# A change to a kernel

A Trainium2 kernel in raw Bass. Each change is traced through the code before it is run; then its result is given, and at the end why.

## The inputs

From the reference program:

~~~python
D_MODEL = 1024
BATCH = 1
SEQ = 512
DEPTH = 1
HEAD_DIM = 64
H_NSA = 4
H_DIL = 6
H_SB = 6
DIL_PAIRS = ((128, 1), (512, 4), (2048, 16))
N_DIL_GROUPS = len(DIL_PAIRS)
H_PER_DIL = H_DIL // N_DIL_GROUPS
CMP_LEN = 32
CMP_STRIDE = 16
CMP_HIDDEN = 128
SEL_BLOCK = 64
SEL_TOPK = 16
WIN_NSA = 512
Q_BLOCK = 128
D_FF = 4 * D_MODEL
N_SOFTMAX_HEADS = H_NSA + H_DIL
RMS_EPS = 1e-6
NEG_INF = -1e30
FORCE_BONUS = 1e4
NSA_Q_W = H_NSA * HEAD_DIM
NSA_KV_W = 6 * HEAD_DIM
NSA_GATE_W = 3 * H_NSA
DIL_W = 3 * H_DIL * HEAD_DIM
SB_W = 3 * H_SB * HEAD_DIM
D_PROJ = NSA_Q_W + NSA_KV_W + NSA_GATE_W + DIL_W + SB_W
PROJ_SPLITS = (NSA_Q_W, NSA_Q_W + NSA_KV_W, NSA_Q_W + NSA_KV_W + NSA_GATE_W,
               NSA_Q_W + NSA_KV_W + NSA_GATE_W + DIL_W)
D_CAT = (H_NSA + H_PER_DIL + H_SB) * HEAD_DIM
DEPTH_2 = 2
CHUNK = 64
N_MIXERS = 2
RWKV_HEAD = 64
RWKV_HEADS = D_MODEL // RWKV_HEAD
DECAY_LORA = 64
AAA_LORA = 64
MV_LORA = 32
GATE_LORA = 160
GN_EPS = 64e-5
CONV_WIDTH = 31
def setup_inputs(seed=0):
    out = dict(first_inputs(seed))
    for name, value in second_inputs(seed + 1).items():
        if name != "x":
            out[name + "_2"] = value
    return out
def setup_inputs(seed=0):
    import zlib
    import numpy as np
    out = dict(_drawn_inputs(seed))
    spreads = {}
    factors = {'norm_mix': 3.493,
     'qk_gain_nsa': 8.0,
     'qk_gain_dil': 8.0,
     'cmp_pe': 2.995,
     'mem_norm_g_2': 8.0,
     'norm_xattn_g_2': 8.0,
     'rwkv_w1_2': 3.434,
     'rwkv_w2_2': 3.43,
     'rwkv_ln_g_2': 3.316,
     'rwkv_ln_b_2': 8.0,
     'conv_b_in_2': 7.59,
     'conv_dw_b_2': 4.285,
     'conv_ln_g_2': 2.875,
     'conv_ln_b_2': 8.0,
     'conv_b_out_2': 5.16}
    for name, (base, spread) in spreads.items():
        noise = np.random.default_rng([zlib.crc32(name.encode()), seed]).standard_normal(out[name].shape)
        drawn = base * np.exp(spread * noise) if base else spread * noise
        out[name] = jnp.asarray(drawn.astype(out[name].dtype))
    for name, factor in factors.items():
        out[name] = (out[name] * factor).astype(out[name].dtype)
    return out
~~~

## The kernel

This version passes the check below. Parts that the changes do not touch are left out, as marked.

~~~python
from contextlib import ExitStack
import numpy as np
import concourse.bass as bass
from concourse import mybir
F32 = mybir.dt.float32
F32R = mybir.dt.float32r
ACT = mybir.ActivationFunctionType
ALU = mybir.AluOpType
AX = mybir.AxisListType
P = 128
T = 512
D = 1024
KD = D // P
HD = 64
NB = T // P
MEM = 256
RING = 4
# ... lines 18 to 41 left out
N_VEC = _at
# ... lines 43 to 54 left out
class Signal:
    def __init__(self, nc, name):
        self.sem = nc.alloc_semaphore(name)
        self.base = 0
    def __call__(self, n):
        return self.base + n
class Mark:
    def __init__(self, signal):
        self.sem, self.base = signal.sem, signal.base
    def __call__(self, n):
        return self.base + n
class Arena:
    def __init__(self, k, start):
        self.k, self.at = k, start
    def tile(self, name, *shape, dtype=F32):
        self.k.tiles += 1
        t = self.k.nc.alloc_sbuf_tensor_at(f"{name}_{self.k.tiles}", [P, *shape], dtype, offset=self.at)
        self.at += 4 * int(np.prod(shape))
        return t
    def split(self, name, *shape):
        return Halves(self.tile(f"{name}_hi", *shape, dtype=F32R), self.tile(f"{name}_lo", *shape, dtype=F32R))
class Core:
    def __init__(self, nc):
        self.nc = nc
        self.signals, self.spare = {}, []
        self.tiles = 0
        self.chunk = 0
        self.first = self.limit = 0
    def tile(self, name, shape, dtype):
        self.tiles += 1
        return self.nc.sbuf_tensor(f"{name}_{self.tiles}", shape, dtype)
# ... lines 86 to 91 left out
    def marks(self, *names):
        self.sig(*names)
        out = [Mark(self.signals[n]) for n in names]
        return out if len(out) > 1 else out[0]
    def advance(self, count, *names):
        for n in names:
            self.signals[n].base += count
# ... lines 99 to 104 left out
    def vec(self, name, i):
        c = VEC[name] + i
        return self.vecs[:, c:c + 1]
    def cst(self, name, w):
        return self.consts[:, CST[name]:CST[name] + w]
class Split:
    def __init__(self, stack, k, name, *shape):
        self.hi = stack.enter_context(k.tile(f"{name}_hi", [P, *shape], F32R))
        self.lo = stack.enter_context(k.tile(f"{name}_lo", [P, *shape], F32R))
class Halves:
    def __init__(self, hi, lo):
        self.hi, self.lo = hi, lo
def as_float(t):
    return t.bitcast(F32)
class Start:
    EPS = [1e-6, 64e-6, 64e-5, 1e-5, 1.0]
    def __init__(self, k, a, hs, st):
        self.k, self.a, self.hs = k, a, hs
# ... lines 123 to 134 stand in the diff
        k.bias = {value: k.eps[:, n:n + 1] for n, value in enumerate(self.EPS)}
    def sync(self, sp):
        k = self.k
        for m in range(KD):
            sp.dma_start(k.x[:, m, :], self.a["x"][:, m, :]).then_inc(self.landed[m].sem, 16)
            if m % 2:
                n = m // 2
                sp.dma_start(k.raw[:, n, :], k.wall[k.first + n]).then_inc(self.slots[n].sem, 16)
    def tensor(self, pe):
# ... lines 144 to 159 stand in the diff
                act.activation(k.w.hi[:, n, :], k.raw[:, n, :], ACT.Copy).then_inc(self.hi.sem, 1)
        act.wait_ge(self.consts.sem, self.consts(16))
# ... lines 162 to 168 stand in the diff
        v.memset(k.negones[:, :], -1.0).then_inc(self.made.sem, 1)
        for n, value in enumerate(self.EPS):
            v.memset(k.eps[:, n:n + 1], value).then_inc(self.made.sem, 1)
# ... lines 172 to 195 stand in the diff
                g.tensor_copy(k.squares[:, :], self.sq[:, 0, :]).then_inc(ac.sem, 1)
            else:
                g.wait_ge(ac.sem, ac(m))
                g.tensor_tensor(k.squares[:, :], k.squares[:, :], self.sq[:, m % 2, :], ALU.add).then_inc(ac.sem, 1)
def open_ring(k, arena, n_chunks):
    rests = Arena(k, arena.at)
    k.raw, k.w = arena.tile("raw", RING, 1024), Halves(arena.tile("w_hi", RING, 1024, dtype=F32R), None)
    k.w.lo = rests.tile("w_lo", RING, 1024, dtype=F32R)
    k.lead = RING
    k.first, k.limit = k.chunk, k.chunk + n_chunks
def close_ring(k):
# ... lines 207 to 224 left out
class Linear:
    def __init__(self, k, m_tiles, kt, src, act=None, vector=None, pool=None, width=T, feed=None, unroll=False,
                 norm=False, bank=0, ready=None, prev=None, fill=None, release=False, middle=None, packed=False):
        self.k, self.kt, self.src, self.act, self.evict, self.pool = k, kt, src, act, vector, pool
        self.width, self.feed, self.norm, self.bank, self.ready, self.unroll = width, feed, norm, bank, ready, unroll
        self.prev, self.fill, self.middle = prev, fill, middle
        self.released = k.marks("inputs_released") if release else None
        if release:
            k.advance(kt - 1, "inputs_released")
        self.m_tiles = m_tiles
        self.marks = k.marks("chunk_used", "bank_free", "weights_hi", "weights_lo", "fed")
        self.norm_marks = k.marks("summed", "root", "inverse", "squares_added")
        self.per, self.packed = -(-kt // 8), packed
        self.n_groups, N = m_tiles // 4, m_tiles * kt // 8 if packed else m_tiles * self.per
        assert not packed or (unroll and m_tiles * kt % 8 == 0)
        self.chunk, self.c0 = k.chunk, k.chunk - k.first
        self.n_split = min(N, k.limit - k.chunk - AHEAD)
        self.lead = k.lead
        self.n_load = min(N, k.limit - k.chunk - self.lead)
        self.ending = self.n_split < N
        self.raw, self.w, self.slots = k.raw, k.w, k.slots()
        k.chunk += N
        k.advance(N, "chunk_used", "weights_hi", "weights_lo")
        k.advance(m_tiles, "bank_free")
        self.summed = k.marks("tile_summed")
        if packed:
            k.advance(sum(1 for m in range(m_tiles) if (m + 1) * kt % 8), "tile_summed")
        if norm:
            k.advance(1, "summed", "root", "inverse")
        if feed is not None:
            k.advance(kt, "fed")
    def sync(self, sp):
        used, free, hi_r, lo_r, fed = self.marks
        lead = self.lead
        def load(i, j):
            if lead == RING:
                sp.wait_ge(used.sem, used(i * RING + (j + 1)))
            else:
                sp.wait_ge(lo_r.sem, lo_r(i * RING + (j + 1 + AHEAD)))
# ... lines 264 to 274 left out
    def tensor(self, pe):
        k, src, kt, per, width = self.k, self.src, self.kt, self.per, self.width
        used, free, hi_r, lo_r, fed = self.marks
        summed, root, inverse, added = self.norm_marks
        other = 4 - self.bank
        def packed_tile(m):
            for q in range(kt):
                n, place = divmod(m * kt + q, 8)
                if place == 0 or q == 0:
                    pe.wait_ge(lo_r.sem, lo_r(n + 1))
# ... lines 285 to 287 left out
                hi, lo = self.w.hi[:, w[0], w[1]], self.w.lo[:, w[0], w[1]]
# ... lines 289 to 296 left out
        def sums(out, n, q, c, first, last):
            t = 8 * c + q
            w = ((self.c0 + n) % RING, slice(q * P, (q + 1) * P))
            hi, lo = self.w.hi[:, w[0], w[1]], self.w.lo[:, w[0], w[1]]
# ... lines 301 to 305 left out
        if self.prev is not None:
            pe.wait_ge(free.sem, free(RING - self.prev))
        if self.packed:
            for m in range(self.m_tiles):
                if not (m < 4 and self.prev is not None):
                    pe.wait_ge(free.sem, free(m + 1))
# ... lines 312 to 314 left out
        for i in range(self.n_groups) if by_tile else passes(
# ... lines 316 to 318 left out
            if first_group and self.feed is not None:
                assert per == 1
                for q in range(kt):
                    pe.wait_ge(fed.sem, fed(q + 1))
                    for j in range(4):
                        if q == 0:
                            pe.wait_ge(lo_r.sem, lo_r(j + 1))
                            pe.wait_ge(free.sem, free(j + 1))
# ... lines 327 to 330 left out
            for j in range(4):
                if not (first_group and self.prev is not None):
                    pe.wait_ge(free.sem, free(i * 4 + (j + 1)))
                for c in range(per):
                    n = j * per + c
                    pe.wait_ge(lo_r.sem, lo_r(i * (4 * per) + (n + 1)))
# ... lines 337 to 369 left out
    def scalar(self, e):
        k, per = self.k, self.per
        used, free, hi_r, lo_r, fed = self.marks
# ... lines 373 to 375 left out
        def step(i, n):
# ... lines 377 to 380 left out
            e.activation(self.w.hi[:, s, :], self.raw[:, s, :], ACT.Copy).then_inc(hi_r.sem, 1)
# ... lines 382 to 397 left out
    def gpsimd(self, e):
        k, per = self.k, self.per
        used, free, hi_r, lo_r, fed = self.marks
        def step(i, n):
            s = (self.c0 + n + AHEAD) % RING
            e.wait_ge(hi_r.sem, hi_r(i * (4 * per) + (n + 1 + AHEAD)))
            e.tensor_tensor(self.w.lo[:, s, :], self.raw[:, s, :], as_float(self.w.hi[:, s, :]), ALU.subtract
                            ).then_inc(lo_r.sem, 1)
# ... lines 406 to 457 left out
def copy_out(k, out, scale=1.0, width=T):
    used, free = k.marks("chunk_used", "bank_free")
    def act(e, i, j):
        e.wait_ge(used.sem, used(i * 4 + (j + 1)))
# ... lines 462 to 480 stand in the diff
            stage.wait_summed(e, m)
        else:
            e.wait_ge(used.sem, used((m + 1) * per))
        if bias is None:
            ins = e.tensor_tensor(k.x[:, m, :], k.x[:, m, :], k.ps[:, bank + j, :], ALU.add)
        else:
            ins = e.scalar_tensor_tensor(k.x[:, m, :], k.x[:, m, :], k.vec(bias, m), k.ps[:, bank + j, :], ALU.add, ALU.add)
# ... lines 488 to 497 stand in the diff
            rest(e, m)
    def act(e, i, j):
        m = 4 * i + j
        if m == 0 and early is not None:
            early(e)
        e.wait_ge(free.sem, free(m + 1 + RING))
        if m >= 2:
            e.wait_ge(ac.sem, ac(m - 1))
# ... lines 506 to 513 stand in the diff
        e.wait_ge(sq.sem, sq(m + 1))
        if m == 0:
            e.tensor_copy(k.squares[:, :], sqt[:, 0, :]).then_inc(ac.sem, 1)
        else:
            e.wait_ge(ac.sem, ac(m))
            e.tensor_tensor(k.squares[:, :], k.squares[:, :], sqt[:, m % 2, :], ALU.add).then_inc(ac.sem, 1)
    stage = Linear(k, KD, kt, src, vector=vector, act=act if squares else None, pool=pool if squares else None, unroll=True,
                   feed=feed, bank=bank, ready=ready, prev=prev, packed=packed, fill=fill)
# ... lines 522 to 528 stand in the diff
    H = 6
    FIRST = 6
    START = (0, 128, 384, 768)
    TILES = [T_SV, T_SV + 1, T_SV + 2, T_SQ, T_SK, T_SQ + 1, T_SK + 1, T_SQ + 2, T_SK + 2] + list(range(T_SQ))
    def __init__(self, k, a, st, pr, vt, gates, cat, hs, pieces):
        self.k, self.a, self.pr, self.vt, self.gates, self.cat, self.h = k, a, pr, vt, gates, cat, pieces
        self.sticks = [(h, kb) for h in range(self.H) for kb in (3, 2, 1, 0)]
        tile = lambda name, *shape: st.enter_context(k.tile(name, [P, *shape], F32))
        self.sp, self.at, self.gw, self.valid = tile("sb_sp", 2, 1280), tile("sb_at", 2, 1280), tile("gates_w", KD, 12), \
            tile("valid", 1)
        self.used, self.free, self.inverse = k.marks("chunk_used", "bank_free", "inverse")
        self.s = {n: k.marks(n) for n in (
            "gate_w_loaded", "normed", "gate_sums", "gates_made", "gates_masked", "transposed", "transposed_out",
            "z_ready", "softplus_steps", "softplus_log", "softplus_raw", "softplus_ready", "log_weights", "weights_raw",
            "weights_ready", "sb_out", "sb_out_taken", "sb_out_hi")}
        n = len(self.sticks)
        for names, count in ((("gate_w_loaded",), 32), (("normed", "gate_sums"), KD), (("gates_made", "gates_masked"), 1),
                             (("transposed", "transposed_out"), 3),
                             (("z_ready", "softplus_log", "softplus_raw", "softplus_ready", "log_weights", "weights_raw",
                               "weights_ready"), n), (("softplus_steps",), 2 * n), (("sb_out", "sb_out_taken", "sb_out_hi"), self.H)):
            k.advance(count, *names)
    def linear(self, hs, ready):
        return Linear(self.k, N_PROJ, KD, hs, act=self.in_scalar, vector=self.in_vector, pool=self.in_pool,
# ... lines 552 to 593 left out
    def in_vector(self, v, i, j):
# ... lines 595 to 597 left out
        if T_SQ <= self.TILES[t] < T_SK:
            v.scalar_tensor_tensor(out, k.ps[:, j, :], 0.125, k.root[:, :], ALU.mult, ALU.mult).then_inc(self.free.sem, 1)
        else:
            v.tensor_tensor(out, k.ps[:, j, :], k.root[:, :], ALU.mult).then_inc(self.free.sem, 1)
# ... lines 602 to 630 left out
    def turn(self, pe, i):
        pe.wait_ge(self.free.sem, self.free(i + 1 + RING))
# ... lines 633 to 642 left out
        self.done(v.scalar_tensor_tensor(self.h[:, m % 2, :], self.k.x[:, m, :], self.k.vec("norm_mix", m), self.k.root[:, :],
                                         ALU.mult, ALU.mult), "normed")
# ... lines 645 to 661 left out
    def z(self, pe, u):
# ... lines 663 to 672 left out
        if u % 4 == 0:
            pe.wait_ge(self.free.sem, self.free(self.TILES.index(T_SK + h // 2) + 1 + RING))
# ... lines 675 to 723 left out
    def rest(self, v, h):
        o = slice(64 * (h % 2), 64 * (h % 2) + 64)
        self.wait(v, "sb_out_hi", h + 1)
        self.done(v.tensor_tensor(self.cat.lo[o, 3 + h // 2, :], self.k.ps[o, 4, :], as_float(self.cat.hi[o, 3 + h // 2, :]),
                                  ALU.subtract), "sb_out_taken")
# ... lines 729 to 744 left out
def prepare_mixers(k, a, pr, vt, far, kc, vc):
# ... lines 746 to 750 left out
    ld, raw_r, hs, ge, ht, hc, out_r, c1, c2, c3, c4, c5 = k.sig(
# ... lines 752 to 754 left out
    with k.tile("hn_sq", [P, 4, T], F32) as sq, k.tile("hn_rt", [P, 2, T], F32) as rt, \
# ... lines 756 to 758 left out
         k.tile("ck", [P, 4, 32], F32) as tmp, k.nc.Block() as block:
# ... lines 760 to 768 left out
        def _(pe):
# ... lines 770 to 785 left out
            for j in range(32):
                for c in range(2):
# ... lines 788 to 790 left out
                    if j == 31:
                        mm.then_inc(hs.sem, 1)
# ... lines 793 to 819 left out
        def _(act):
# ... lines 821 to 838 left out
            act.activation(tmp[:, 1, 0:N_CMP], k.ps[:, 1, 0:N_CMP], ACT.Square).then_inc(c1.sem, 1)
# ... lines 840 to 843 left out
        def _(v):
# ... lines 845 to 852 left out
            for t in range(n):
# ... lines 854 to 856 left out
                if t == 7:
                    v.wait_ge(c1.sem, c1(1))
                    v.wait_ge(out_r.sem, out_r(2))
                    v.tensor_copy(tmp[:, 0, 0:N_CMP], k.ps[:, 1, 0:N_CMP]).then_inc(c5.sem, 1)
                    v.tensor_copy(vc[0:N_CMP, :], k.ps[0:N_CMP, 2, 0:64]).then_inc(c5.sem, 1)
            v.wait_ge(c3.sem, c3(1))
            v.reciprocal(tmp[:, 3, 0:N_CMP], tmp[:, 2, 0:N_CMP]).then_inc(c4.sem, 1)
# ... lines 864 to 870 left out
def softmax_mixers(k, pr, vt, gates, dist, dist_cmp, kc, vc, cat):
# ... lines 872 to 884 left out
    with k.tile("sm_p", [P, U - 4, T - P], F32) as p_even, k.tile("sm_pc", [P, 2, 4, 32], F32) as p_cmp, \
         k.tile("sm_st", [P, 2, 6, 32], F32) as st, nc.Block() as block:
        pt = vt[:, :, 4:7, :]
        NM, L, W, E, NMM, EL = range(6)
# ... lines 889 to 957 left out
        def _(v):
# ... lines 959 to 995 left out
            def sums(qb, i):
                v.wait_ge(oh.sem, oh(3 * qb + i + 1))
                v.tensor_tensor(cat.lo[:, i, qb * P:(qb + 1) * P], k.ps[:, 6 + (3 * qb + i) % 2, 0:P],
                                as_float(cat.hi[:, i, qb * P:(qb + 1) * P]), ALU.subtract).then_inc(oe.sem, 1)
# ... lines 1000 to 1025 left out
        def _(act):
# ... lines 1027 to 1031 left out
            def merged(qb):
                act.wait_ge(sm.sem, sm(5 * qb + 1))
                for j in range(2):
                    act.activation(stats(qb, E)[:, j:6:2], stats(qb, NM)[:, 12 + j:18:2], ACT.Exp,
                                   scale=-1.0, bias=stats(qb, NMM)[:, j:j + 1]).then_inc(mg.sem, 1)
            def rounded(qb, i):
                act.wait_ge(pv.sem, pv(qb * U + 6 * i + 6))
                act.activation(cat.hi[:, i, qb * P:(qb + 1) * P], k.ps[:, 6 + (3 * qb + i) % 2, 0:P], ACT.Copy
# ... lines 1040 to 1043 left out
            for qb in range(NB):
                for u in range(U):
# ... lines 1046 to 1051 left out
                    act.activation(pt[0:r, 0:nblk, g % 3, :], k.ps[0:r, 4 + g % 2, 0:nblk * P].rearrange(
                        "p (b t) -> p b t", b=nblk), ACT.Copy).then_inc(pt_r.sem, 1)
# ... lines 1054 to 1080 left out
def first_block(k, a):
    nc = k.nc
    with ExitStack() as outer:
        tile = lambda st, name, *shape: st.enter_context(k.tile(name, [P, *shape], F32))
        top = nc.sbuf_usable_end // 64 * 64 - 4 * 12 * T
        cat = Arena(k, top).split("cat", 6, T)
        with ExitStack() as mixers:
# ... lines 1088 to 1092 left out
            with ExitStack() as st:
                hs = Split(st, k, "h", KD, T)
                start = Start(k, a, hs, st)
                projection = Projection(k, a, st, pr, vt, gates, cat, hs, start.xg)
                run(k, start, projection.linear(hs, start.handed), projection)
# ... lines 1098 to 1102 left out
            softmax_mixers(k, pr, vt, gates, dist, dist_cmp, kc, vc, cat)
        low = k.low
        k.retire("picks_loaded", "positions_loaded", "last_loaded", "cmp_loaded", "cmp_raw", "cmp_hidden", "cmp_gelu", "cmp_turned", "cmp_turned_out", "cmp_out",
                 "cmp_sq", "cmp_ss", "cmp_rt", "cmp_inv", "cmp_done", "z_ready", "softplus_steps", "softplus_log",
                 "softplus_raw", "softplus_ready", "log_weights", "weights_raw", "weights_ready", "sb_out", "sb_out_taken",
# ... lines 1108 to 1114 stand in the diff
                v.sem_inc(k.sig("hidden_hi").sem, RING)
                v.sem_inc(k.sig("hidden_lo").sem, RING)
        w_out = residual(k, 6, cat, tmp, gain="norm_mlp", packed=True)
        recurrence = Recurrence(k, a, low)
        up_down = mlp(k, room, hid, tmp, w_out.handed, recurrence.load)
# ... lines 1120 to 1123 left out
def mlp(k, room, hid, tmp, ready, early):
    half = F1 // P // 2
    rl, sq = room.tile("relu", 2, T), room.tile("relu2", 2, T)
    stages = []
    for n in range(2):
        used, free, whole_r, hi, lo = k.marks("chunk_used", "bank_free", "hidden_whole", "hidden_hi", "hidden_lo")
        def act(e, i, j, free=free, hi=hi):
            e.wait_ge(free.sem, free(i * 4 + (j + 1 + RING)))
            e.activation(dyn(hid.hi, i * 4 + j), rl[:, j % 2, :], ACT.Square).then_inc(hi.sem, 1)
        def vector(e, i, j, used=used, free=free, whole_r=whole_r, hi=hi, lo=lo):
            e.wait_ge(used.sem, used(i * 4 + (j + 1)))
            e.wait_ge(hi.sem, hi(i * 4 + (j - 1 + RING)))
            e.wait_ge(lo.sem, lo(i * 4 + (j - 1 + RING)))
            e.scalar_tensor_tensor(rl[:, j % 2, :], k.ps[:, 4 + j, :], 0.0, k.root[:, :], ALU.max, ALU.mult
                                   ).then_inc(free.sem, 1)
            e.wait_ge(free.sem, free(i * 4 + (j + 1 + RING)))
            e.tensor_tensor(sq[:, j % 2, :], rl[:, j % 2, :], rl[:, j % 2, :], ALU.mult).then_inc(whole_r.sem, 1)
            e.wait_ge(whole_r.sem, whole_r(i * 4 + (j + 1)))
            e.wait_ge(hi.sem, hi(i * 4 + (j + 1 + RING)))
            e.tensor_tensor(dyn(hid.lo, i * 4 + j), sq[:, j % 2, :], as_float(dyn(hid.hi, i * 4 + j)), ALU.subtract
                            ).then_inc(lo.sem, 1)
        stages.append(Linear(k, half, KD, k.ahead, act=act, vector=vector, norm=(n == 0), bank=4, prev=KD,
# ... lines 1146 to 1149 left out
        stages.append(residual(k, half, hid, tmp, per=2, squares=(n == 1), ready=made, prev=half, early=early if n else None))
    return stages
class Feed:
    def __init__(self, rec, i, whole, before=None):
        self.k, self.rec, self.i, self.whole, self.before = rec.k, rec, i, whole, before
        self.n = whole.shape[1]
        self.marks = rec.k.marks("mix_based", "mix_made", "fed_hi", "fed")
        self.handed = self.marks[3]
        rec.k.advance(KD, "mix_based", "mix_made", "fed_hi", "fed")
    def base(self, act, m):
        based, made, hi, fed = self.marks
# ... lines 1161 to 1164 left out
        act.activation(self.whole[:, m % self.n, :], rec.h[:, m, :], ACT.Copy, scale=rec.keep(self.i, m)).then_inc(based.sem, 1)
    def mix(self, v, m):
        based, made, hi, fed = self.marks
        rec, out = self.rec, self.whole[:, m % self.n, 1:T]
        v.wait_ge(based.sem, based(m + 1))
        v.scalar_tensor_tensor(out, rec.h[:, m, 0:T - 1], self.k.vec("mu", 8 * self.i + m), out, ALU.mult, ALU.add
                               ).then_inc(made.sem, 1)
    def rounded(self, act, m):
        based, made, hi, fed = self.marks
# ... lines 1174 to 1176 left out
        act.activation(self.rec.xs.hi[:, m, :], self.whole[:, m % self.n, :], ACT.Copy).then_inc(hi.sem, 1)
    def rest(self, v, m):
        based, made, hi, fed = self.marks
        v.wait_ge(hi.sem, hi(m + 1))
        v.tensor_tensor(self.rec.xs.lo[:, m, :], self.whole[:, m % self.n, :], as_float(self.rec.xs.hi[:, m, :]), ALU.subtract
                        ).then_inc(fed.sem, 1)
class MixInputs:
    PARTS = ((1, 5, 0, 64), (4, 6, 64, 64), (5, 7, 128, P), (5, 4, 256, 32))
    def __init__(self, rec, feed):
        k = rec.k
        self.k, self.rec, self.feed = k, rec, feed
        self.marks = k.marks("summed", "root", "inverse", "squares_added")
        k.advance(1, "summed", "root", "inverse")
# ... lines 1190 to 1208 left out
    def scalar(self, act):
# ... lines 1210 to 1212 left out
        act.activation(k.root[:, :], k.ps[:, 4, :], ACT.Sqrt, scale=1.0 / D, bias=k.bias[1e-6]).then_inc(root.sem, 1)
# ... lines 1214 to 1258 left out
class Recurrence:
# ... lines 1260 to 1263 left out
    def __init__(self, k, a, low):
# ... lines 1265 to 1277 left out
        self.xm, self.sq, self.wb = s.tile("xm", 4, T), s.tile("sqk", 2, T), s.tile("lora_b", 2, D)
# ... lines 1279 to 1328 left out
        used, self.free = k.marks("chunk_used", "bank_free")
# ... lines 1330 to 1371 left out
        k, wait, done = self.k, self.wait, self.done
# ... lines 1373 to 1387 left out
        k, wait, done = self.k, self.wait, self.done
# ... lines 1389 to 1454 left out
        k, wait, done = self.k, self.wait, self.done
# ... lines 1456 to 1463 left out
        k, wait, done = self.k, self.wait, self.done
# ... lines 1465 to 1475 left out
        wait, done = self.wait, self.done
# ... lines 1477 to 1479 left out
    def small(self, g, p):
        wait, done = self.wait, self.done
        sm, E, Em = self.sm[:, p, :], self.E[:, p % 2], self.Em[:, p % 2]
        wait(g, "grown", 2 * p + 2)
        done(g.tensor_copy(sm[:, 0:4], Em[:, :, 0]), "small")
        done(g.tensor_copy(sm[:, 8:12], E[:, :, P]), "small")
        done(g.tensor_tensor(sm[:, 4:8], Em[:, :, 0], E[:, :, P], ALU.mult), "small")
# ... lines 1487 to 1498 left out
        k, wait, done = self.k, self.wait, self.done
# ... lines 1500 to 1512 left out
        done(v.tensor_tensor(cut(K_), cut(K_), Em[:, :, 1:P + 1], ALU.mult), "vec")
        wait(v, "key_normed", p + 1)
        done(v.tensor_tensor(B_, A_, B_, ALU.mult), "vec")
        wait(v, "vec", 4 * p + 2)
        done(v.scalar_tensor_tensor(cut(A_), cut(A_), -1.0, E[:, :, 0:P], ALU.mult, ALU.mult), "vec")
        done(v.tensor_tensor(cut(B_), cut(B_), Em[:, :, 1:P + 1], ALU.mult), "vec")
# ... lines 1519 to 1534 left out
        k, wait = self.k, self.wait
# ... lines 1536 to 1559 left out
        k, wait, done = self.k, self.wait, self.done
# ... lines 1561 to 1573 left out
    def solve_steps(self, v, batch):
        wait, done = self.wait, self.done
# ... lines 1576 to 1586 left out
        for s in range(31):
            rows, cols = 31 - s, s + 1
            tmp = self.outer[:, s % 2, 0:rows * cols].rearrange("p (a b) -> p a b", a=rows)
# ... lines 1590 to 1604 left out
        wait, done = self.wait, self.done
# ... lines 1606 to 1619 left out
        k, wait, done = self.k, self.wait, self.done
# ... lines 1621 to 1636 left out
        k, wait, done = self.k, self.wait, self.done
# ... lines 1638 to 1652 left out
        k, wait, done = self.k, self.wait, self.done
# ... lines 1654 to 1666 left out
        k, wait, done = self.k, self.wait, self.done
# ... lines 1668 to 1684 left out
        k, wait, done = self.k, self.wait, self.done
# ... lines 1686 to 1696 left out
        k, wait, done = self.k, self.wait, self.done
# ... lines 1698 to 1706 left out
        k, wait, done = self.k, self.wait, self.done
# ... lines 1708 to 1718 left out
        k, wait, done = self.k, self.wait, self.done
# ... lines 1720 to 1726 left out
        k, wait, done = self.k, self.wait, self.done
# ... lines 1728 to 1734 left out
        k, wait, done = self.k, self.wait, self.done
# ... lines 1736 to 1741 left out
        k, wait, done = self.k, self.wait, self.done
# ... lines 1743 to 1750 left out
        k, wait, done = self.k, self.wait, self.done
# ... lines 1752 to 1761 left out
        k, wait, done = self.k, self.wait, self.done
# ... lines 1763 to 1770 left out
        k, wait, done = self.k, self.wait, self.done
# ... lines 1772 to 1776 left out
        k, wait, done = self.k, self.wait, self.done
# ... lines 1778 to 1781 left out
        k, wait, done = self.k, self.wait, self.done
# ... lines 1783 to 1793 left out
        k, wait, done = self.k, self.wait, self.done
# ... lines 1795 to 1812 left out
        wait, done = self.wait, self.done
# ... lines 1814 to 1822 left out
        k, wait, done = self.k, self.wait, self.done
# ... lines 1824 to 1832 left out
        k, wait, done = self.k, self.wait, self.done
# ... lines 1834 to 1841 left out
        k, wait, done = self.k, self.wait, self.done
# ... lines 1843 to 1847 left out
        k, wait, done = self.k, self.wait, self.done
# ... lines 1849 to 1858 left out
        k, wait, done = self.k, self.wait, self.done
# ... lines 1860 to 1865 left out
        k, wait, done = self.k, self.wait, self.done
# ... lines 1867 to 1870 left out
        k, wait, done = self.k, self.wait, self.done
# ... lines 1872 to 1878 left out
        k, wait, done = self.k, self.wait, self.done
# ... lines 1880 to 1882 left out
        k, wait, done = self.k, self.wait, self.done
# ... lines 1884 to 2021 left out
class GroupNorm:
    def __init__(self, k, a, recurrence, z, mem, sq, ms, room):
        self.k, self.a, self.z, self.mem, self.sqm, self.ms = k, a, z, mem, sq, ms
        self.y, self.bonus, self.inner = recurrence.RA[:, 0], recurrence.vv, recurrence.inner_g
        self.wb, self.picks = room.tile("gwb", 2, D), room.tile("gpick", -(-(N_CONST - CST["pick"]) // 8) * 8)
        self.sqt, self.rtt = room.tile("gsq", 2, T), room.tile("grt", 2, T)
        self.marks = k.marks("gn_mean", "gn_centred", "gn_squared", "gn_summed", "gn_root", "gn_inverse", "gn_spread",
                             "lora_out", "gn_scaled", "gn_shifted", "gn_done", "z_hi", "z_lo")
        self.memory = k.marks("squared", "summed", "root", "inverse", "normed", "fed_hi", "fed")
        self.loaded = k.marks("lora_loaded", "memory_loaded")
        self.splits = k.marks("weights_hi", "weights_lo")
        self.handed, self.fed = self.marks[12], self.memory[6]
        self.added = k.marks("squares_joined")
        k.advance(KD - 1, "squares_joined")
        self.slots = k.slots()
        k.advance(KD, "gn_mean", "gn_centred", "gn_squared", "gn_summed", "gn_spread", "lora_out", "gn_scaled", "gn_shifted",
                  "gn_done", "z_hi", "z_lo", "squared", "normed", "fed_hi", "fed")
        k.advance(1, "gn_root", "gn_inverse", "summed", "root", "inverse")
        k.advance(32, "lora_loaded")
        k.advance(16, "memory_loaded")
    def sync(self, sp):
        k, a = self.k, self.a
        ld, ml = self.loaded
        hi_r, lo_r = self.splits
# ... lines 2046 to 2061 left out
    def tensor(self, pe):
        k, y, rows = self.k, self.y, 2 * KD
        me, ce, sq, va, rt, iv, sp_r, go, n1, n2, nd, zh, zl = self.marks
        squared, summed, root, inverse, normed, hi, fed = self.memory
# ... lines 2066 to 2100 left out
    def scalar(self, act):
        k, y, rows = self.k, self.y, 2 * KD
        me, ce, sq, va, rt, iv, sp_r, go, n1, n2, nd, zh, zl = self.marks
        squared, summed, root, inverse, normed, hi, fed = self.memory
        ld, ml = self.loaded
        hi_r, lo_r = self.splits
# ... lines 2107 to 2136 left out
    def gpsimd(self, g):
        k, squared = self.k, self.memory[0]
        hi_r, lo_r = self.splits
# ... lines 2140 to 2147 left out
    def vector(self, v):
        k, y, rows = self.k, self.y, 2 * KD
        me, ce, sq, va, rt, iv, sp_r, go, n1, n2, nd, zh, zl = self.marks
        squared, summed, root, inverse, normed, hi, fed = self.memory
# ... lines 2152 to 2178 left out
        def rest(m):
            v.wait_ge(zh.sem, zh(m + 1))
            v.tensor_tensor(self.z.lo[:, m, :], y[:, m, :], as_float(self.z.hi[:, m, :]), ALU.subtract).then_inc(zl.sem, 1)
# ... lines 2182 to 2190 left out
class MemoryKeys:
    def __init__(self, k, km, vt, turned):
        self.k, self.km, self.vt, self.raw = k, km, vt, turned
        self.used, self.free, self.tr, self.te = k.marks("chunk_used", "bank_free", "transposed", "transposed_out")
        k.advance(4, "transposed", "transposed_out")
# ... lines 2196 to 2215 left out
class Attention:
    U = 16
    def __init__(self, k, km, vt, at):
        self.k, self.km, self.vt = k, km, vt
        self.q, small = at(0).tile("q", KD, T), at(16)
        self.p, self.st, self.pt = small.tile("xp", 4, MEM), small.tile("xst", 3, 16), at(80).tile("xpt", 2, 2, T)
        self.out = Halves(at(0).tile("os_hi", KD, T, dtype=F32R), at(64).tile("os_lo", KD, T, dtype=F32R))
        self.marks = k.marks("scores", "maxima", "exps", "sums_inverted", "scaled", "transposed", "transposed_out",
                             "pv_done", "mixer_out_hi", "mixer_out")
        self.handed = self.marks[9]
        k.advance(self.U, "scores", "maxima", "exps", "sums_inverted", "scaled")
        k.advance(self.U // 2, "transposed", "transposed_out", "pv_done", "mixer_out_hi", "mixer_out")
# ... lines 2228 to 2238 left out
        return Linear(k, KD, KD, k.ahead, vector=vector, act=act, fill=self.tensor_step, norm=True, bank=4, unroll=True,
                      ready=ready, prev=KD)
# ... lines 2241 to 2283 left out
    def vector_step(self, v, t):
        k, st = self.k, self.st
# ... lines 2286 to 2299 left out
    def scalar_step(self, act, t):
        k, st = self.k, self.st
# ... lines 2302 to 2317 left out
        if n is not None:
            act.wait_ge(po.sem, po(n + 1))
            act.activation(self.out.hi[:, n, :], k.ps[:, self.out_bank(n), :], ACT.Copy).then_inc(oh.sem, 1)
# ... lines 2321 to 2333 left out
class Conformer:
    PAIR_OPS = 2 * (TAPS - PE_TAPS)
    BOUNDS = (0, 0, 12, 34, 48, 70, 96, 118, 140)
    def __init__(self, k, at, top, ready, prev):
        self.k = k
        room = at(17)
        self.u, self.sg = at(0).tile("conv_u", KD, T + TAPS - 1), room.tile("conv_s", 2, T)
        self.rt, self.y, self.diag = room.tile("ln_rt", T), at(64).tile("conv_y", KD, T), at(80).tile("conv_dg", 4, PE_TAPS, P)
        self.sq = Arena(k, top).tile("ln_sq", KD, T)
        self.out = Halves(at(0).tile("ys_hi", KD, T, dtype=F32R), at(80).tile("ys_lo", KD, T, dtype=F32R))
        self.used, self.free, self.sig_r, self.scaled = k.marks("chunk_used", "bank_free", "sigmoid_made", "normed_sums")
        self.dg, self.padz, self.summed, self.added, self.kept = k.marks("diagonals", "zeroed", "taps_summed", "taps_added",
                                                                         "conv_taken")
        self.norm = k.marks("gn_mean", "gn_centred", "gn_squared", "gn_var", "gn_root", "gn_inverse", "gn_scaled",
                            "gn_shifted", "fed_hi", "fed")
        self.handed = self.norm[9]
        self.linear = Linear(k, 2 * KD, KD, k.ahead, act=self.inputs_scalar, vector=self.inputs_vector, pool=self.inputs_pool,
                             fill=self.inputs_tensor, unroll=True, norm=True, bank=4, ready=ready, prev=prev)
        k.advance(KD, "sigmoid_made", "taps_summed", "conv_taken")
        k.advance(2 * KD, "normed_sums")
        k.advance(KD * PE_TAPS, "diagonals")
        k.advance(1, "zeroed", "gn_mean", "gn_var", "gn_root", "gn_inverse")
        k.advance(KD * (TAPS - PE_TAPS), "taps_added")
        k.advance(KD, "gn_centred", "gn_squared", "gn_scaled", "gn_shifted", "fed_hi", "fed")
# ... lines 2358 to 2368 left out
    def inputs_vector(self, v, i, j):
# ... lines 2370 to 2377 left out
        v.scalar_tensor_tensor(u[:, f, TAPS - 1:], k.ps[:, 4 + j - 1, :], k.vec("cb_in", f), sg[:, f % 2, :],
                               ALU.add, ALU.mult).then_inc(self.free.sem, 2)
# ... lines 2380 to 2392 left out
    def taps_tensor(self, pe, m):
# ... lines 2394 to 2396 left out
        pe.wait_ge(self.free.sem, self.free(2 * m + 2 + RING))
# ... lines 2398 to 2407 left out
    def inputs_scalar(self, act, i, j):
# ... lines 2409 to 2413 left out
        if f >= 2:
            act.wait_ge(self.free.sem, self.free(2 * (f - 1) + RING))
# ... lines 2416 to 2419 left out
        for t in range(PE_TAPS):
            act.activation(self.diag[:, f % 4, t, :], k.ident, ACT.Copy, scale=self.tap(f, t)).then_inc(self.dg.sem, 1)
# ... lines 2422 to 2433 left out
    def variance_tensor(self, pe, m):
        sq = self.norm[2]
        pe.wait_ge(sq.sem, sq(m + 1))
# ... lines 2437 to 2446 left out
    def memory_vector(self, v, i, j):
# ... lines 2448 to 2450 left out
        me, ce, sq, va, rt, iv, n1, n2, hi, fed = self.norm
# ... lines 2452 to 2458 left out
        def rest(m):
            v.wait_ge(hi.sem, hi(m + 1))
            v.tensor_tensor(self.out.lo[:, m, :], y[:, m, :], as_float(self.out.hi[:, m, :]), ALU.subtract
                            ).then_inc(fed.sem, 1)
# ... lines 2463 to 2469 left out
    def memory_scalar(self, act, i, j):
        k, y, m = self.k, self.y, 4 * i + j
        me, ce, sq, va, rt, iv, n1, n2, hi, fed = self.norm
# ... lines 2473 to 2475 left out
        if m == 12:
            for n in range(KD):
                act.wait_ge(ce.sem, ce(n + 1))
                act.activation(self.sq[:, n, :], y[:, n, :], ACT.Square).then_inc(sq.sem, 1)
        if m == 14:
            act.wait_ge(va.sem, va(1))
            act.activation(self.rt[:, :], k.ps[:, 1, :], ACT.Sqrt, scale=1.0 / D, bias=k.bias[1e-5]).then_inc(rt.sem, 1)
        if m == 15:
            for n in range(KD):
                act.wait_ge(n1.sem, n1(n + 1))
                act.activation(y[:, n, :], y[:, n, :], ACT.Silu, bias=k.vec("cln_b", n)).then_inc(n2.sem, 1)
                act.wait_ge(n2.sem, n2(n + 1))
                act.activation(self.out.hi[:, n, :], y[:, n, :], ACT.Copy).then_inc(hi.sem, 1)
def conv_ffn(k, layer, at, tmp, ready, gain=None):
    w0 = VEC[f"fdw{layer}"]
    a_ = Halves(at(64).tile("ffn_a_hi", FFN_PARTS[0], T, dtype=F32R), at(0).tile("ffn_a_lo", FFN_PARTS[0], T, dtype=F32R))
    room = at(88)
# ... lines 2493 to 2496 left out
    before = 0
    for part, FT in enumerate(FFN_PARTS):
        used, free, ub_r, cv, silu, hi, lo = k.marks("chunk_used", "bank_free", "ffn_copied", "ffn_conv", "ffn_silu",
                                                     "hidden_hi", "hidden_lo")
        def act(e, i, j, free=free, cv=cv, silu=silu, hi=hi):
            f = 2 * i + j // 2
            if j % 2:
                e.wait_ge(cv.sem, cv(6 * f + 6))
                e.activation(sg[:, f % 2, :], k.ps[:, 4 + j - 1, :], ACT.Silu).then_inc(silu.sem, 1)
                e.wait_ge(free.sem, free(2 * f + 2 + RING))
                e.activation(a_.hi[:, f, :], tm[:, f % 2, :], ACT.Copy).then_inc(hi.sem, 1)
        def vector(e, i, j, used=used, free=free, ub_r=ub_r, cv=cv, silu=silu, hi=hi, lo=lo, before=before):
# ... lines 2509 to 2516 left out
            for t in (2, 1, 0):
                for jj in range(2):
# ... lines 2519 to 2521 left out
                    col = k.vecs[:, c:c + 1]
# ... lines 2523 to 2532 left out
            e.tensor_tensor(tm[:, f % 2, :], sg[:, f % 2, :], k.ps[:, 4 + j, :], ALU.mult).then_inc(free.sem, 2)
            e.wait_ge(hi.sem, hi(f + 1))
            e.tensor_tensor(a_.lo[:, f, :], tm[:, f % 2, :], as_float(a_.hi[:, f, :]), ALU.subtract).then_inc(lo.sem, 1)
# ... lines 2536 to 2539 left out
        stages.append(Linear(k, 2 * FT, KD, k.ahead, act=act, vector=vector, pool=None if part else pool, unroll=True,
# ... lines 2541 to 2545 left out
        stages.append(residual(k, FT, a_, tmp, squares=(part == 1), gain=gain if part else None, ready=lo, prev=2 * FT,
# ... lines 2547 to 2549 left out
class FinalNorm:
    def __init__(self, k, out):
        self.k, self.out = k, out
        self.marks = k.marks("summed", "root", "inverse", "normed", "squares_added", "stored")
        k.advance(1, "summed", "root", "inverse")
        k.advance(KD, "normed")
        k.advance(16 * KD, "stored")
# ... lines 2557 to 2560 left out
    def scalar(self, act):
        k, summed, root = self.k, self.marks[0], self.marks[1]
        act.wait_ge(summed.sem, summed(1))
        act.activation(k.root[:, :], k.ps[:, 4, :], ACT.Sqrt, scale=1.0 / D, bias=k.bias[1e-6]).then_inc(root.sem, 1)
    def vector(self, v):
# ... lines 2566 to 2569 left out
        for m in range(KD):
            v.scalar_tensor_tensor(k.x[:, m, :], k.x[:, m, :], k.vec("final", m), k.root[:, :], ALU.mult, ALU.mult
# ... lines 2572 to 2580 left out
def second_block(k, a, recurrence, result):
    nc = k.nc
    low, top = k.low, nc.sbuf_usable_end // 64 * 64 - 4 * 2 * KD * T
    at = lambda kb: Arena(k, low + 1024 * kb)
    assert low + 144 * 1024 <= top
    ring = at(96)
    k.raw, k.w = ring.tile("raw", RING, 1024), ring.split("w", RING, 1024)
    k.lead, k.first, k.limit = RING + AHEAD, k.chunk, k.n_chunks
# ... lines 2589 to 2595 stand in the diff
    gn = GroupNorm(k, a, recurrence, z, at(24).tile("mem", KD, MEM), at(16).tile("sqm", KD, MEM), ms, room)
    assert room.at <= top + 24 * 1024
    keys = MemoryKeys(k, km, vt, turned)
    def keys_scalar(act, i, j):
        m = 4 * i + j
# ... lines 2601 to 2604 left out
    out = residual(k, KD, z, tmp, gain="xattn0", ready=gn.handed, prev=0, fill=keys.turn, early=keys.turned)
    stages = [gn, kv, out]
    for layer in range(2):
        attention = Attention(k, km, vt, at)
        q = attention.queries(out.handed)
        os_ = residual(k, KD, attention.out, tmp, gain=f"ffn{layer}", ready=attention.handed, prev=KD)
        ffn = conv_ffn(k, layer, at, tmp, os_.handed, gain="mix1" if layer == 0 else None)
# ... lines 2612 to 2614 left out
        conformer = Conformer(k, at, top, ffn[-1].handed, KD)
        again = MemoryKeys(k, km, vt, turned)
        kv = conformer.memory(again, ms)
        out = residual(k, KD, conformer.out, tmp, bias="cb_out", gain="xattn1", ready=conformer.handed, prev=2 * KD,
# ... lines 2619 to 2622 left out
def build(nc, a, out):
# ... lines 2624 to 2628 left out
    k.root = nc.alloc_sbuf_tensor("root", [P, T], F32)
    k.vecs = nc.alloc_sbuf_tensor("vecs", [P, N_VEC], F32)
# ... lines 2631 to 2639 left out
    with ExitStack() as ring:
        ring.enter_context(k.tile("fence", [P, 2 * RING * 1024 + 16], F32))
# ... lines 2642 to 2658 left out
def layout(i):
# ... lines 2660 to 2679 left out
    vecs = {"norm_mix": col(n["norm_mix"][0]), "norm_mlp": col(n["norm_mlp"][0]), "mem_norm": col(n["mem_norm_g_2"]),
# ... lines 2681 to 2744 left out
~~~

## The check

Each version is built for the chip and then run in the instruction-level simulator with its race detector on. The run must end, and the outputs must be finite and agree with the reference within bounds. A version can fail by a data race, a semaphore race, a deadlock, NaN or inf, wrong values, a read of memory that it has not written, or a refusal by the build. The simulator fills memory that was never written with NaN and refuses most reads of bytes that still belong to an earlier tile.

## Change 1, to the kernel above

~~~diff
--- before.py
+++ after.py
@@ -123,12 +123,12 @@
         self.sq, self.xg = st.enter_context(k.tile("sq0", [P, 2, T], F32)), st.enter_context(k.tile("xg0", [P, 2, T], F32))
         self.landed = [k.marks(f"x{m}_landed") for m in range(KD)]
         self.vecs, self.consts, self.made = k.marks("vecs_landed", "consts_landed", "made")
-        self.marks = k.marks("squared", "squares_added", "gained", "ahead_hi", "ahead_lo")
+        self.marks = k.marks("squared", "squares_added", "ahead_hi", "ahead_lo")
         self.free, self.used, self.hi, self.lo = k.sig("bank_free", "chunk_used", "weights_hi", "weights_lo")
         self.hi, self.lo = k.marks("weights_hi", "weights_lo")
         self.slots = k.slots()
-        self.handed = self.marks[4]
-        k.advance(KD, "squared", "squares_added", "gained", "ahead_hi", "ahead_lo")
+        self.handed = self.marks[3]
+        k.advance(KD, "squared", "squares_added", "ahead_hi", "ahead_lo")
         k.advance(16, "vecs_landed", "consts_landed", *(f"x{m}_landed" for m in range(KD)))
         k.advance(2 + len(self.EPS), "made")
         k.advance(RING, "chunk_used")
@@ -144,16 +144,16 @@
         pe.wait_ge(self.made.sem, self.made(2 + len(self.EPS)))
     def scalar(self, act):
         k = self.k
-        sq, ac, gained, hi, lo = self.marks
+        sq, ac, hi, lo = self.marks
         act.dma_start(k.vecs[:, :], self.a["vecs"]).then_inc(self.vecs.sem, 16)
         act.dma_start(k.consts[:, :], self.a["consts"][:, 0:N_KEEP]).then_inc(self.consts.sem, 16)
+        act.wait_ge(self.vecs.sem, self.vecs(16))
         for m in range(KD):
             act.wait_ge(self.landed[m].sem, self.landed[m](16))
+            act.activation(self.hs.hi[:, m, :], k.x[:, m, :], ACT.Copy, scale=k.vec("norm_mix", m)).then_inc(hi.sem, 1)
             if m >= 2:
                 act.wait_ge(ac.sem, ac(m - 1))
             act.activation(self.sq[:, m % 2, :], k.x[:, m, :], ACT.Square).then_inc(sq.sem, 1)
-            act.wait_ge(gained.sem, gained(m + 1))
-            act.activation(self.hs.hi[:, m, :], self.xg[:, m % 2, :], ACT.Copy).then_inc(hi.sem, 1)
             if m in (1, 3):
                 n = m // 2
                 act.wait_ge(self.slots[n].sem, self.slots[n](16))
@@ -162,7 +162,7 @@
         act.wait_ge(self.made.sem, self.made(2 + len(self.EPS)))
     def vector(self, v):
         k = self.k
-        sq, ac, gained, hi, lo = self.marks
+        sq, ac, hi, lo = self.marks
         v.sem_inc(self.free.sem, RING)
         v.sem_inc(self.used.sem, RING)
         v.memset(k.ones[:, :], 1.0).then_inc(self.made.sem, 1)
@@ -172,24 +172,18 @@
         v.wait_ge(self.vecs.sem, self.vecs(16))
         def rest(m):
             v.wait_ge(hi.sem, hi(m + 1))
-            v.tensor_tensor(self.hs.lo[:, m, :], self.xg[:, m % 2, :], as_float(self.hs.hi[:, m, :]), ALU.subtract
-                            ).then_inc(lo.sem, 1)
+            v.scalar_tensor_tensor(self.hs.lo[:, m, :], k.x[:, m, :], k.vec("norm_mix", m), as_float(self.hs.hi[:, m, :]),
+                                   ALU.mult, ALU.subtract).then_inc(lo.sem, 1)
         for m in range(KD):
-            v.wait_ge(self.landed[m].sem, self.landed[m](16))
-            if m >= 2:
-                v.wait_ge(lo.sem, lo(m - 1))
-            v.tensor_scalar(self.xg[:, m % 2, :], k.x[:, m, :], k.vec("norm_mix", m), None, ALU.mult).then_inc(gained.sem, 1)
-            if m:
-                rest(m - 1)
+            rest(m)
             if m in (2, 4):
                 n = m // 2 - 1
                 v.wait_ge(self.hi.sem, self.hi(n + 1))
                 v.tensor_tensor(k.w.lo[:, n, :], k.raw[:, n, :], as_float(k.w.hi[:, n, :]), ALU.subtract
                                 ).then_inc(self.lo.sem, 1)
-        rest(KD - 1)
     def gpsimd(self, g):
         k = self.k
-        sq, ac, gained, hi, lo = self.marks
+        sq, ac, hi, lo = self.marks
         for m in range(KD):
             g.wait_ge(sq.sem, sq(m + 1))
             if m == 0:
@@ -462,19 +456,17 @@
         e.activation(dyn(out, i * 4 + j)[:, 0:width], k.ps[:, j, 0:width], ACT.Copy, scale=scale).then_inc(free.sem, 1)
     return act
 class Scratch:
-    def __init__(self, squared, gained):
-        self.squared, self.gained = squared, gained
-def scratch(st, k):
-    return Scratch(st.enter_context(k.tile("sqr", [P, 2, T], F32)), st.enter_context(k.tile("x_gained", [P, 2, T], F32)))
+    def __init__(self, squared):
+        self.squared = squared
 def residual(k, kt, src, tmp, per=1, bias=None, squares=True, gain=None, feed=None, early=None, bank=0, ready=None, prev=None,
              packed=False, fill=None):
     used, free, sq, ac = k.marks("chunk_used", "bank_free", "squared", "squares_added")
-    gained, hi_r, lo_r = k.marks("gained", "ahead_hi", "ahead_lo")
-    sqt, xg, ahead = tmp.squared, tmp.gained, k.ahead
+    hi_r, lo_r = k.marks("ahead_hi", "ahead_lo")
+    sqt, ahead = tmp.squared, k.ahead
     def rest(e, m):
         e.wait_ge(hi_r.sem, hi_r(m + 1))
-        e.tensor_tensor(ahead.lo[:, m, :], xg[:, m % 2, :], as_float(ahead.hi[:, m, :]), ALU.subtract
-                        ).then_inc(lo_r.sem, 1)
+        e.scalar_tensor_tensor(ahead.lo[:, m, :], k.x[:, m, :], k.vec(gain, m), as_float(ahead.hi[:, m, :]), ALU.mult,
+                               ALU.subtract).then_inc(lo_r.sem, 1)
     def vector(e, i, j):
         m = 4 * i + j
         if packed:
@@ -488,10 +480,6 @@
         ins.then_inc(free.sem, 1)
         if gain is None:
             return
-        e.wait_ge(free.sem, free(m + 1 + RING))
-        if m >= 2:
-            e.wait_ge(lo_r.sem, lo_r(m - 1))
-        e.tensor_scalar(xg[:, m % 2, :], k.x[:, m, :], k.vec(gain, m), None, ALU.mult).then_inc(gained.sem, 1)
         if m:
             rest(e, m - 1)
         if m == KD - 1:
@@ -506,8 +494,7 @@
         if gain is None:
             e.activation(sqt[:, m % 2, :], k.x[:, m, :], ACT.Square).then_inc(sq.sem, 1)
             return
-        e.wait_ge(gained.sem, gained(m + 1))
-        e.activation(ahead.hi[:, m, :], xg[:, m % 2, :], ACT.Copy).then_inc(hi_r.sem, 1)
+        e.activation(ahead.hi[:, m, :], k.x[:, m, :], ACT.Copy, scale=k.vec(gain, m)).then_inc(hi_r.sem, 1)
         e.activation(sqt[:, m % 2, :], k.x[:, m, :], ACT.Square).then_inc(sq.sem, 1)
     def pool(e, i, j):
         m = 4 * i + j
@@ -522,7 +509,7 @@
     if squares:
         k.advance(KD, "squared", "squares_added")
     if gain is not None:
-        k.advance(KD, "gained", "ahead_hi", "ahead_lo")
+        k.advance(KD, "ahead_hi", "ahead_lo")
     stage.handed = lo_r
     return stage
 class Projection:
@@ -1108,7 +1095,7 @@
                  "sb_out_hi", "gate_sums", "gates_made", "gates_masked", "biased", "weights", "small_steps")
         k.ahead, hid = Arena(k, low + 32 * 1024).split("ahead", KD, T), Arena(k, low + 64 * 1024).split("hidden", F1 // P // 2, T)
         room = Arena(k, low + 128 * 1024)
-        tmp = Scratch(room.tile("sqr", 2, T), room.tile("x_gained", 2, T))
+        tmp = Scratch(room.tile("sqr", 2, T))
         with nc.Block() as block:
             @block.vector
             def _(v):
@@ -2589,7 +2576,7 @@
     room = Arena(k, low + 148 * 1024)
     k.ahead = Arena(k, top).split("ahead", KD, T)
     small = at(24)
-    tmp = Scratch(small.tile("sqr", 2, T), small.tile("x_gained", 2, T))
+    tmp = Scratch(small.tile("sqr", 2, T))
     ms, km, vt = at(32).split("ms", KD, MEM), at(48).tile("km", KD, MEM), at(56).tile("vt", 2, D)
     turned = Arena(k, top + 24 * 1024).tile("kv_turned", KD, MEM)
     z = Halves(at(0).tile("z_hi", KD, T, dtype=F32R), at(80).tile("z_lo", KD, T, dtype=F32R))
~~~

### Trace

1. The diff, hunk by hunk.
 - `Start.__init__`: "gained" leaves the marks, so they unpack as four. `handed` becomes `marks[3]`.
 - `Start.scalar`: adds a wait on `vecs(16)`. `hs.hi[:, m]` now comes from `k.x` with `scale=k.vec("norm_mix", m)`, before the Square.
 - `Start.vector`: the `xg` product and its waits go. `rest` recomputes x times gain and subtracts hi, once per m.
 - `Start.gpsimd`: the unpacking only.
 - `Scratch`: loses `gained`, and the `scratch` helper is removed.
 - `residual`: `rest`, `vector`, `act` and `advance` drop `xg` and "gained".
 - `first_block` and `second_block`: `x_gained` (2·512·4 = 4096 bytes per partition) is no longer allocated.

2. Mark order. `self.marks = k.marks("squared", "squares_added", "ahead_hi", "ahead_lo")` unpacks as `sq, ac, hi, lo` in scalar, vector and gpsimd. Index 3 is `ahead_lo`, the signal that index 4 was before. `k.advance(KD, ...)` drops the same name, so bases and increments agree: eight increments each of squared, squares_added, ahead_hi and ahead_lo.

3. `Start` on ScalarE, first trips. The queue issues both DMAs, waits `vecs(16)`, then at m=0 waits `landed[0](16)`, writes `hs.hi[:, 0]` and increments hi to 1, then writes `sq[:, 0]`. Can the pointer scale read unloaded bytes? `act.wait_ge(self.vecs.sem, self.vecs(16))` precedes it, and 16 is the full DMA count. Nothing before the vecs DMA on this queue blocks, so the wait ends. At m=1 the same happens into slot 1, then the split of `raw[:, 0]`. At m=2, hi reaches 3 before the wait `ac(1)`. That wait needs only GpSimd's copy of `sq[:, 0]`, which follows `sq(1)`. At m=7, hi reaches 8, then `ac(6)` frees slot 1 (last used by m=5).

4. `Start` on VectorE. The removed waits are `landed[m]`, `lo(m - 1)` and the one on `gained` in scalar. `rest(m)` now reads `k.x[:, m]` directly: is the DMA write ordered before it? `v.wait_ge(hi.sem, hi(m + 1))` is met by the activation that itself followed `landed[m](16)`. The chain DMA, ScalarE, VectorE therefore holds for m=0, 3 and 7. The wait `lo(m - 1)` protected only `xg` slots, which have no writer here now. `vecs` is still waited for on VectorE.

5. Does the moved `rest` close a cycle? At m=2 VectorE needs hi(3), which ScalarE gives without anything from VectorE beyond its constants. Then VectorE waits `self.hi(1)`, the split done by ScalarE at m=1. At m=4 it needs hi(5), then the split from m=3. ScalarE's remaining waits, beyond the one on VectorE's constants, are on DMAs and GpSimd, and GpSimd waits only on ScalarE and itself, in the printed lines. The graph is acyclic.

6. The tile `xg0` is still allocated and goes to `Projection` as `pieces`, so `self.h`. It is no longer initialised by `Start`. The printed writer fills `self.h[:, m % 2, :]` in full with a `scalar_tensor_tensor` and signals "normed". The reader stands in left-out lines, but that signal is the producer's and predates the change. `Projection`'s products never depended on the old contents.

7. Operand legality. A Copy activation with a pointer scale is already used in `Feed.base` (`scale=rec.keep(...)`). Output to an F32R tile by activation is already `ahead.hi`'s form. The new `scalar_tensor_tensor` takes `k.x`, a [P,1] column, and the float view of hi: all SBUF, all starting at partition 0. The Trainium skill's vector page makes a pair of SBUF inputs dangerous when they start in different quadrants; here both start in quadrant 0. Output is F32R from VectorE, as the former `tensor_tensor` gave.

8. Values. Previously hi was the rounding of the stored product p and lo was p − hi. Now ScalarE forms x·g in fp32 with one rounding on its affine, and VectorE forms x·g in fp32 and subtracts hi. Whatever hi rounds to, lo holds the remainder of the fp32 product, so hi + lo is as accurate as before. A one-ulp difference between the two products would be absorbed in lo.

9. `residual`, traced. VectorE at m=0 adds PSUM into `x[:, 0]` and increments free; no rest. ScalarE waits `free(0+1+RING)`, then writes `ahead.hi[:, 0]` (hi=1) and the square. VectorE at m=1 writes `x[:, 1]`, then `rest(0)` waits `hi_r(1)` and reads `x[:, 0]`. Is that same-engine read-after-write covered, since `e.wait_ge(free.sem, free(m + 1 + RING))` was removed? Yes: free(1), then ScalarE, then hi(1), then VectorE is a completion chain. At m=4, rest(3) uses hi(4), which follows the write of `x[:, 3]`. At m=7, rest(6) then rest(7) with hi(8), which requires free(8), already issued. No wait points forward.

10. Write-after-read on x. The extra readers are ScalarE's Copy and VectorE's `rest`. A later residual rewrites x on VectorE, which has waited hi(8), so every Copy read has completed. For VectorE's own late reads, `ahead_lo` is `stage.handed`, which the printed consumers pass as `ready`, so PE products come after lo, and the next x write waits on `used` from those products. Covered. The Square's read of x existed before.

11. Could `ahead.hi` now be written too early over older data? `gained(m+1)` was after free(m+1); the act still waits free(m+1+RING). That free comes after VectorE waited `used` or the packed sum for this stage's matmul m, and PE completes matmuls in order, so readers of the old `ahead` from earlier stages are done. In `second_block`, `Conformer.sq` shares `top` with `ahead.hi`; its variance matmuls precede the residual's on PE, so the same wait closes it. `turned` at top + 24 KiB lies over `ahead.lo` tiles 4 to 7. The first `rest` there, rest(4), still stands after x tile 5's wait, as before.

12. Addresses. In `first_block`, `room` holds sqr at 128–132 KiB past low, and relu and relu2 move from 136–144 to 132–140. Might `recurrence.load`, run early in the last mlp residual, write 132–136, formerly idle? The recurrence's layout and load lines are left out, so this cannot be settled; the verdict does not rest on it. In `second_block` sqr stays at 24–28 and only 28–32 is vacated; `mem` still overlaps as it did.

13. Stale names. The printed lines no longer use `tmp.gained`, `scratch(` or "gained"; the retire list in view lacks it.

14. Weighing. No printed line shows a missing order, a stale read or a cycle. The riskiest new access is VectorE's read of `k.x` in `rest`, closed by `e.wait_ge(hi_r.sem, hi_r(m + 1))` over ScalarE's free wait. The remaining doubt is relu's shifted address against the unseen recurrence layout. The version is expected to pass.

Verdict before the run: it passes the check (chance of passing: 85 in 100).

### Result

The version failed with a semaphore race.

~~~text
SemaphoreRace: Pool (I-1347) increments semaphore 118:weights_lo from 2 to 3 and is not ordered after PE (I-117)'s wait for it >= 1, which can be met by DVE (I-1509) (incremented it to 1) and also by this update: on hardware the wait may pass after either.
~~~

## Trying a fix

`Start.vector` makes the first two `weights_lo` increments on DVE; Pool's later split in `Linear.gpsimd` makes the one from 2 to 3. PE's wait for 1 should count DVE's first. Formerly DVE issued `gained` for m=3 and later after that increment, ScalarE waited for it before later squares, and Pool waited for those squares. Deleting `act.wait_ge(gained.sem, gained(m + 1))` removed that chain: ScalarE, and Pool through `squared`, can now pass `Start` while DVE has split nothing. Pool's increment is then after neither PE's wait nor the increments it counted. A repair must order Pool's first split after both DVE increments. One wait for `self.lo(2)` at the end of `Start.gpsimd` does so without restoring the product tile. Printed `residual` lines split no weights, so they need no such wait.

~~~diff
--- before.py
+++ after.py
@@ -192,4 +192,5 @@
                 g.wait_ge(ac.sem, ac(m))
                 g.tensor_tensor(k.squares[:, :], k.squares[:, :], self.sq[:, m % 2, :], ALU.add).then_inc(ac.sem, 1)
+        g.wait_ge(self.lo.sem, self.lo(2))
 def open_ring(k, arena, n_chunks):
     rests = Arena(k, arena.at)
~~~

Pool's 2 to 3 increment now follows DVE's increments to 1 and 2, so it cannot stand in for either. The wait comes after all eight `squares_added` increments, so ScalarE is never held by it, and DVE needs only `ahead_hi` and `weights_hi` from ScalarE; no cycle forms. No count or tile changes. The remaining risk is a second fault hidden behind this one, chiefly the shifted `relu` tiles against the recurrence's early load, whose addresses are not printed. Chance of passing: 83 in 100.

The patched version passed the check.

The pass shows the lost order restored and no second fault that the check finds; the patched version was not run on a chip. The patch cures the fault and keeps the whole change. It gives up Pool starting its first `Linear` split before VectorE's second split has landed. "ScalarE is never held by it" holds only inside `Start`: PE's later `lo_r` waits need Pool's splits, so work after those products can be held indirectly. "A repair must order Pool's first split after both DVE increments" is too strict: ordering that split after PE's waits that count only those increments would also do.

## Why change 1 failed

For a wait for at least a count, an increment that it did not count, but that could stand in for one that it counted, must be ordered after the wait or after the increments that it counted; the race detector tests this. The deleted wait on `gained` gave the second order, though it looked like a guard of the product tile only.

A chip could be harmed too (not run): the count does not say who raised it, so PE could read `w.lo` before VectorE writes it.

The trace in hindsight. Steps 4 and 5 missed the lost order, and step 14's "No printed line shows a missing order" is false. Step 4 dealt with the removed waits, then asked only whether `k.x`, `vecs` and the `xg` slots stayed ordered. Step 5 noted that ScalarE gives its signals "without anything from VectorE beyond its constants" and used this only to rule out a cycle. That sentence is the lost order.

The question that finds it is what holds Pool's first split in `Linear.gpsimd` behind VectorE's splits in `Start.vector`. The former prints just `e.wait_ge(hi_r.sem, ...)`, so the answer leads back through ScalarE to `gained`.

The doubt in step 12 about relu's moved address came to nothing in the simulator: the patched version has the same layout.

To carry over. When a change removes a cross-engine wait, check every semaphore that two engines increment in turn, and, for each wait that should count only the first engine's increments, name the remaining chain that puts the second engine's first increment after those increments or after the wait itself.
